# A change to a kernel

A Trainium2 kernel in Tile for eight cores. Each change is traced through the code before it is run; then its result is given, and at the end why.

## The inputs

From the reference program:

~~~python
D_MODEL = 1024
BATCH = 1
SEQ = 256
DEPTH = 1
C_CONV = D_MODEL
K_CONV = 31
HEAD_DIM = 64
N_HEADS = D_MODEL // HEAD_DIM
N_KV_HEADS = N_HEADS // 8
GROUP = N_HEADS // N_KV_HEADS
WINDOW = 128
Q_BLOCK = 128
N_EXPERTS = 32
TOP_K = 4
D_FF = D_MODEL
SWIGLU_LIMIT = 7.0
SWIGLU_ALPHA = 1.702
MOE_BLOCK = 128
EPS = 1e-5
N_GLU = 2 * C_CONV
N_Q = N_HEADS * HEAD_DIM
N_KV = N_KV_HEADS * HEAD_DIM
N_GATE = 2 * D_MODEL
N_IN = N_GLU + N_Q + 2 * N_KV + N_GATE
kernel_name = "hybrid_conformer_swa_sink_alibi_moe"
_drawn_inputs = setup_float32
def setup_float32(seed: int = 0) -> dict:
    key = jax.random.key(0)
    ks = jax.random.split(key, 26)
    f = jnp.float32
    nrm = lambda k, shape, s: jax.random.normal(k, shape, f) * s
    D, F, E = D_MODEL, D_FF, N_EXPERTS
    return {
        "x": nrm(ks[0], (BATCH, SEQ, D), 1.0),
        "g_mix": 1.0 + nrm(ks[1], (D,), 0.05),
        "w_in": nrm(ks[2], (D, N_IN), D ** -0.5),
        "b_in": nrm(ks[3], (N_IN,), 0.02),
        "conv_w": nrm(ks[4], (K_CONV, C_CONV), K_CONV ** -0.5),
        "conv_b": nrm(ks[5], (C_CONV,), 0.02),
        "conv_ln_g": 1.0 + nrm(ks[6], (C_CONV,), 0.05),
        "conv_ln_b": nrm(ks[7], (C_CONV,), 0.02),
        "w_conv_out": nrm(ks[8], (C_CONV, D), C_CONV ** -0.5),
        "b_conv_out": nrm(ks[9], (D,), 0.02),
        "attn_sinks": nrm(ks[10], (N_HEADS,), 0.5),
        "w_attn_out": nrm(ks[11], (N_Q, D), N_Q ** -0.5),
        "b_attn_out": nrm(ks[12], (D,), 0.02),
        "w_out": nrm(ks[13], (D, D), D ** -0.5),
        "g_ffn": 1.0 + nrm(ks[14], (D,), 0.05),
        "w_router": nrm(ks[15], (D, E), D ** -0.5),
        "b_router": nrm(ks[16], (E,), 0.01),
        "w_gate": nrm(ks[17], (E, D, F), D ** -0.5),
        "b_gate": nrm(ks[18], (E, F), 0.02),
        "w_up": nrm(ks[19], (E, D, F), D ** -0.5),
        "b_up": nrm(ks[20], (E, F), 0.02),
        "w_down": nrm(ks[21], (E, F, D), F ** -0.5),
        "b_down": nrm(ks[22], (E, D), 0.02),
        "g_final": 1.0 + nrm(ks[23], (D,), 0.05),
    }
def setup_float32(seed=0):
    import zlib
    import numpy as np
    out = dict(_drawn_inputs(seed))
    spreads = {}
    factors = {'conv_ln_b': 3.074, 'b_gate': 6.501, 'b_up': 8.0, 'b_down': 6.139}
    for name, (base, spread) in spreads.items():
        noise = np.random.default_rng([zlib.crc32(name.encode()), seed]).standard_normal(out[name].shape)
        drawn = base * np.exp(spread * noise) if base else spread * noise
        out[name] = __import__('jax').numpy.asarray(drawn.astype(out[name].dtype))
    for name, factor in factors.items():
        out[name] = (out[name] * factor).astype(out[name].dtype)
    return out
def setup_inputs():
    return {k: jnp.asarray(v).astype(jnp.bfloat16) for k, v in setup_float32(0).items()}
~~~

## The kernel

This version passes the check below.

~~~python
from contextlib import ExitStack
from concourse import mybir
import concourse.bass as bass
import numpy as np
BF = mybir.dt.bfloat16
F32 = mybir.dt.float32
ALU = mybir.AluOpType
ACT = mybir.ActivationFunctionType
AX = mybir.AxisListType
ENG = mybir.EngineType
G8 = [list(range(8))]
EIGHT = ("core_a", "core_b", "hbm")
CAP = 64
NBUF = 7
NBUF2 = 3
DEPTH = 4
W2 = (7, 8, 9)
EPS = 1e-5
def input_shard_spec():
    v8 = (EIGHT,)
    return {
        "conv_b": v8, "conv_ln_g": v8, "conv_ln_b": v8, "b_conv_out": v8, "b_attn_out": v8,
        "conv_w": (None, EIGHT),
        "w_conv_out": (None, EIGHT), "w_attn_out": (None, EIGHT), "w_out": (EIGHT, None),
        "w_gate": (EIGHT, None, None), "w_up": (EIGHT, None, None), "w_down": (EIGHT, None, None),
        "b_gate": (EIGHT, None), "b_up": (EIGHT, None), "b_down": (EIGHT, None),
        "attn_sinks": (EIGHT,),
    }
def kernel(tc, ins, outs):
    nc = tc.nc
    V, S, P, T, Y = nc.vector, nc.scalar, nc.gpsimd, nc.tensor, nc.sync
    slopes_np = np.array([[-(2.0 ** (-(i + 1) / 2.0)) for i in range(16)]], dtype=np.float32)
    slopes_d = nc.inline_tensor(slopes_np, name="slopes_d")
    def row(ap):
        return ap.rearrange("(o n) -> o n", o=1)
    with ExitStack() as es:
        sb = es.enter_context(tc.sbuf_pool(name="sb", bufs=1))
        wp = es.enter_context(tc.tile_pool(name="wts", bufs=NBUF))
        pp = es.enter_context(tc.psum_pool(name="ps", bufs=8))
        late = es.enter_context(ExitStack())
        early_cm = tc.sbuf_pool(name="early", bufs=1)
        early = early_cm.__enter__()
        es.enter_context(tc.manual_schedule(engines={ENG.PE, ENG.DVE, ENG.Activation, ENG.Pool, ENG.SP}))
        STAG = dict(xg="ug", rv2="og", fin="hfa", ysb="part", part2="rv", x3="sg0", hfb="OT", ob="OT", rmoj="u10", rmfj="u10",
                    hTf="u11", wrf="sg1", g4="aT1", sli="aT0")
        ETAG = dict(wca="x", junk2="hT", sc="dg", gt="wkk", st="pT", dgr="e6", t0="e1", za="e1", tb="e2", sq="e3", vsb="e3b", w1="e4", w2="e5", qw="e1", kw="e2", gw0="e2", gw1="e5",
                    t1="e1", d_="e4", th="e5", dd="e6", yy="dg", dgv="e2")
        def tl(shape, dt=BF, name=None):
            return sb.tile(shape, dt, name=name, tag=STAG.get(name, name))
        def el(shape, dt=BF, name=None):
            return early.tile(shape, dt, name=name, tag=ETAG.get(name, name))
        def ps(name):
            return pp.tile([128, 512], F32, tag="ps", name=name)
        def psb(name):
            return pp.tile([128, 1024], BF, tag="ps", name=name)
        onf = tl([128, 128], F32, name="onf")
        V.memset(onf[:], 1.0 / 1024.0)
        stg = tl([8, 512], F32, name="stg")
        ug = tl([128, 8, 256], name="ug")
        og = tl([128, 8, 256], name="og")
        rv = tl([128, 8, 256], name="rv")
        hfa = tl([128, 2, 1024], name="hfa")
        Wa = tl([128, 2, 32], F32, name="Wa")
        prev = []
        def paced(out, in_, depth=DEPTH):
            d = Y.dma_start(out=out, in_=in_)
            if depth and len(prev) >= depth:
                tc.add_manual_dep(d.ins, prev[-depth].ins.name, mybir.DependencyInfo(mybir.DependencyClass.Sync, mybir.DependencyReason.DATA), reason="pace")
            prev.append(d)
        x = el([128, 2, 1024], name="x")
        xd = ins["x"][0].rearrange("(t p) d -> p t d", p=128)
        b_in = ins["b_in"]
        rowa = tl([50, 128], name="rowa")
        rowb = tl([44, 128], name="rowb")
        wi = ins["w_in"].rearrange("(k p) n -> p k n", p=128)
        wz = el([128, 8, 6, 128], name="wz")
        wo = el([128, 1024], name="wo")
        for t in range(2):
            Y.dma_start(out=x[:, t, :], in_=xd[:, t, :])
        Y.dma_start(out=rowa[42:50, :], in_=ins["g_mix"].rearrange("(j n) -> j n", j=8))
        Y.dma_start(out=rowa[0:42, :], in_=b_in.rearrange("(j n) -> j n", j=42))
        Y.dma_start(out=rowb[0:31, :], in_=ins["conv_w"][:, :])
        Y.dma_start(out=rowb[31:32, :], in_=row(ins["conv_b"]))
        pid = nc.partition_id()
        c128 = pid * 128
        kv = pid // 4
        for j, off in ((0, 0), (1, 1024)):
            S.dma_start(out=wz[:, :, j, :], in_=wi[:, :, bass.ds(c128 + off, 128)])
        wkk = el([128, 8, 128], name="wkk")
        Y.dma_start(out=wkk[:, :, 0:64], in_=wi[:, :, bass.ds(kv * 64 + 3072, 64)])
        Y.dma_start(out=wz[:, :, 2, :], in_=wi[:, :, bass.ds(c128 + 2048, 128)])
        Y.dma_start(out=wz[:, :, 3, 64:128], in_=wi[:, :, bass.ds(kv * 64 + 3200, 64)])
        for j, off in ((4, 3328), (5, 4352)):
            paced(wz[:, :, j, :], wi[:, :, bass.ds(c128 + off, 128)])
        iop = el([128, 128], F32, name="iop")
        P.iota(iop[:], [[1, 128]], base=0, channel_multiplier=-1, allow_small_or_imprecise_dtypes=True)
        mh = tl([128, 2], F32, name="mh")
        V.memset(mh[:], -0.5)
        wrm = tl([128, 2], F32, name="wrm")
        S.activation(wrm[:], mh[:, 0:2], ACT.Tanh)
        onb = tl([128, 128], name="onb")
        V.memset(onb[:], 1.0)
        idb = tl([128, 128], name="idb")
        V.tensor_scalar(idb[:], iop[:], 0.0, None, ALU.is_equal)
        idf = tl([128, 128], F32, name="idf")
        V.tensor_scalar(idf[:], iop[:], 0.0, None, ALU.is_equal)
        on1 = tl([128, 128], F32, name="on1")
        V.memset(on1[:], 1.0)
        u = el([128, 286], name="u")
        V.memset(u[:, 0:30], 0.0)
        def warm(n):
            p_ = ps("warm")
            for i in range(2 * n):
                T.matmul(p_[:, 0:128], onb[:], onb[:], start=True, stop=True)
        kb = tl([128, 1], name="kb")
        for h in range(2):
            P.dma_start(out=kb[h * 64:(h + 1) * 64, :], in_=b_in[3072:3200].rearrange("(n o) -> n o", o=1)[bass.ds(kv * 64, 64), :])
        slp = tl([128, 2], F32, name="slp")
        P.dma_start(out=slp[:], in_=slopes_d[:, bass.ds(pid * 2, 2)].broadcast_to([128, 2]))
        dst = el([128, 384], F32, name="dst")
        P.iota(dst[:, 0:128], [[-1, 128]], base=0, channel_multiplier=1, allow_small_or_imprecise_dtypes=True)
        P.iota(dst[:, 128:384], [[-1, 256]], base=128, channel_multiplier=1, allow_small_or_imprecise_dtypes=True)
        with tc.collective(replica_groups=G8, shared_outs=[stg[:], ug[:], og[:], rv[:], hfa[:], Wa[:]], sems=9) as cc:
            warm(10)
            ss = tl([128, 2], F32, name="ss")
            junk = el([128, 1024], name="junk2")
            V.scalar_tensor_tensor(junk[:], x[:, 0, :], 1.0, x[:, 0, :], ALU.mult, ALU.mult, accum_out=ss[:, 0:1])
            S.activation(junk[:], x[:, 1, :], ACT.Square, accum_out=ss[:, 1:2])
            pts = [psb(f"hTp{k2}") for k2 in range(4)]
            def xt(t):
                for k in range(8):
                    T.transpose(pts[k // 2][:, (k % 2) * 256 + t * 128: (k % 2) * 256 + (t + 1) * 128], x[:, t, k * 128:(k + 1) * 128], idb[:])
            xt(0)
            pr = psb("pr")
            T.transpose(pr[:, 0:50], rowa[:], idb[0:50, 0:50])
            xt(1)
            cv = tl([128, 50], F32, name="cv")
            V.tensor_copy(cv[:], pr[:, 0:50])
            hT = el([128, 8, 256], name="hT")
            rs = tl([128, 2], F32, name="rs")
            for k2 in range(4):
                if k2 < 2:
                    V.tensor_tensor(hT[:, 2 * k2:2 * k2 + 2, :], pts[k2][:, 0:512].rearrange("p (a b) -> p a b", a=2),
                                    cv[:, 42 + 2 * k2:44 + 2 * k2].unsqueeze(2).broadcast_to([128, 2, 256]), ALU.mult)
                    if k2 == 0:
                        V.tensor_scalar(rs[:], ss[:], 1.0 / 1024.0, EPS, ALU.mult, ALU.add)
                else:
                    for kk in range(2):
                        k = k2 * 2 + kk
                        S.activation(hT[:, k, :], pts[k2][:, kk * 256:(kk + 1) * 256], ACT.Copy, scale=cv[:, 42 + k:43 + k])
            P.tensor_tensor(rs[:], rs[:], mh[:, 0:2], ALU.pow)
            def zmm(j, name):
                p_ = ps(name)
                for k in range(8):
                    T.matmul(p_[:, 0:256], wz[:, k, j, :], hT[:, k, :], start=(k == 0), stop=(k == 7))
                return p_
            prw = psb("prw")
            T.transpose(prw[:, 0:32], rowb[0:32, :], idb[0:32, 0:32])
            cw = tl([128, 32], F32, name="cw")
            V.tensor_scalar(cw[:, 0:31], prw[:, 0:31], 0.5, None, ALU.mult)
            V.tensor_copy(cw[:, 31:32], prw[:, 31:32])
            cb = tl([128, 5], F32, name="cb")
            V.tensor_copy(cb[:, 0:3], cv[:, 0:24].rearrange("p (j e) -> p j e", e=8)[:, :, bass.ds(pid, 1)])
            V.tensor_copy(cb[:, 3:5], cv[:, 26:42].rearrange("p (j e) -> p j e", e=8)[:, :, bass.ds(pid, 1)])
            hb = tl([128, 5], F32, name="hb")
            V.tensor_scalar(hb[:], cb[:], 0.5, None, ALU.mult)
            pa = zmm(0, "pglua")
            dgr = el([128, 2, 128], F32, name="dgr")
            for t in range(2):
                V.tensor_scalar(dgr[:, t, :], idf[:], rs[:, t:t + 1], None, ALU.mult)
            prb = ps("prb")
            T.matmul(prb[:, 0:256], on1[:], dgr[:].rearrange("p a b -> p (a b)"), start=True, stop=True)
            rb = el([128, 256], F32, name="rb")
            pb = zmm(1, "pglub")
            dg = el([128, 31, 128], name="dg")
            def diag(eng, lo, hi):
                for k in range(lo, hi):
                    if eng is S:
                        S.activation(dg[:, k, :], idb[:], ACT.Copy, scale=cw[:, k:k + 1])
                    else:
                        eng.tensor_scalar(dg[:, k, :], idb[:], cw[:, k:k + 1], None, ALU.mult)
            diag(V, 0, 5)
            diag(S, 8, 11)
            diag(P, 14, 20)
            S.copy(rb[:], prb[:, 0:256])
            w1 = el([128, 256], F32, name="w1")
            V.tensor_tensor(w1[:], pa[:, 0:256], rb[:], ALU.mult)
            za = el([128, 256], F32, name="za")
            S.activation(za[:], w1[:], ACT.Identity, bias=cb[:, 0:1])
            w2 = el([128, 256], F32, name="w2")
            V.tensor_tensor(w2[:], pb[:, 0:256], rb[:], ALU.mult)
            tb = el([128, 256], F32, name="tb")
            S.activation(tb[:], w2[:], ACT.Tanh, bias=hb[:, 1:2], scale=0.5)
            diag(V, 5, 8)
            diag(S, 11, 14)
            V.scalar_tensor_tensor(u[:, 30:286], tb[:], 1.0, za[:], ALU.add, ALU.mult)
            diag(V, 20, 31)
            P.tensor_copy(wkk[:, :, 64:128], wkk[:, :, 0:64])
            pc = ps("pconv")
            for k in range(31):
                T.matmul(pc[:, 0:256], dg[:, k, :], u[:, k:k + 256], start=(k == 0), stop=(k == 30))
            P.affine_select(dst[:, 0:128], dst[:, 0:128], [[-1, 128]], ALU.is_ge, 1e30, base=0, channel_multiplier=1)
            P.affine_select(dst[:, 128:384], dst[:, 128:384], [[-1, 256]], ALU.is_ge, 1e30, base=128, channel_multiplier=1)
            P.affine_select(dst[:, 128:384], dst[:, 128:384], [[1, 256]], ALU.is_ge, 1e30, base=-1, channel_multiplier=-1)
            snk = tl([128, 2], name="snk")
            P.dma_start(out=snk[:], in_=row(ins["attn_sinks"]).broadcast_to([128, 2]))
            bv = tl([128, 64], name="bv")
            P.dma_start(out=bv[:], in_=row(b_in[3200:3328])[:, bass.ds(kv * 64, 64)].broadcast_to([128, 64]))
            rowc = tl([12, 128], name="rowc")
            for i, nm in enumerate(("conv_ln_g", "conv_ln_b", "b_conv_out", "b_attn_out")):
                P.dma_start(out=rowc[i:i + 1, :], in_=row(ins[nm]))
            P.dma_start(out=rowc[4:12, :], in_=ins["g_ffn"].rearrange("(j n) -> j n", j=8))
            vsb = el([128, 256], name="vsb")
            V.tensor_scalar(vsb[:], pc[:, 0:256], cw[:, 31:32], None, ALU.add)
            sq = el([128, 256], name="sq")
            S.activation(sq[:], vsb[:], ACT.Square)
            st = el([1, 512], F32, name="st")
            pst = [ps("pstat0"), ps("pstat1")]
            T.matmul(pst[0][0:1, 0:256], onb[:, 0:1], vsb[:], start=True, stop=True)
            T.matmul(pst[1][0:1, 0:256], onb[:, 0:1], sq[:], start=True, stop=True)
            V.tensor_copy(st[:, 0:256], pst[0][0:1, 0:256])
            S.copy(st[:, 256:512], pst[1][0:1, 0:256])
            inc = cc.remote_dma_broadcast_einops(stg[:], st[:], remote_sem=cc.sems[0], repeat="R p f -> S (R p) f")
            cc.wait_inc(cc.sems[0], inc, acquire=[stg[:]])
            wca = el([128, 2, 8, 128], name="wca")
            for i, nm in enumerate(("w_conv_out", "w_attn_out")):
                paced(wca[:, i, :, :], ins[nm].rearrange("(k p) n -> p k n", p=128))
            paced(wo[:], ins["w_out"][:, :])
            pk = ps("pk")
            for k in range(8):
                T.matmul(pk[:, 0:256], wkk[:, k, :], hT[:, k, :], start=(k == 0), stop=(k == 7))
            kbf = tl([128, 1], F32, name="kbf")
            V.tensor_copy(kbf[:], kb[:])
            kw = el([128, 256], F32, name="kw")
            V.tensor_tensor(kw[:], pk[:, 0:256], rb[:], ALU.mult)
            kT = el([128, 256], name="kT")
            V.tensor_scalar(kT[:], kw[:], kbf[:], None, ALU.add)
            pq = zmm(2, "pq")
            qw = el([128, 256], F32, name="qw")
            V.tensor_tensor(qw[:], pq[:, 0:256], rb[:], ALU.mult)
            qT = el([128, 256], name="qT")
            V.tensor_scalar(qT[:], qw[:], cb[:, 2:3], 0.125, ALU.add, ALU.mult)
            pv = ps("pv")
            vv = el([128, 2, 64], name="vv")
            for t in range(2):
                for k in range(8):
                    T.matmul(pv[:, t * 64:(t + 1) * 64], hT[:, k, t * 128:(t + 1) * 128], wz[:, k, 3, 64:128], start=(t + k == 0), stop=(t == 1 and k == 7))
            sc = el([128, 2, 384], F32, name="sc")
            mx = tl([128, 2, 2], F32, name="mx")
            for hd in range(2):
                p_ = ps(f"psc{hd}")
                r = slice(hd * 64, hd * 64 + 64)
                T.matmul(p_[:, 0:128], qT[r, 0:128], kT[r, 0:128], start=True, stop=False)
                T.matmul(p_[:, 128:384], qT[r, 128:256], kT[r, 0:256], start=False, stop=True)
                V.scalar_tensor_tensor(sc[:, hd, :], dst[:], slp[:, hd:hd + 1], p_[:, 0:384], ALU.mult, ALU.add)
            snf = tl([128, 2, 1], F32, name="snf")
            nm_ = tl([128, 2, 2], F32, name="nm_")
            ee = tl([128, 2, 2], F32, name="ee")
            V.tensor_reduce(mx[:, :, 0:1], sc[:, :, 0:128], AX.X, ALU.max)
            V.tensor_copy(snf[:, :, 0], snk[:])
            V.tensor_reduce(mx[:, :, 1:2], sc[:, :, 128:384], AX.X, ALU.max)
            for t in range(2):
                V.scalar_tensor_tensor(vv[:, t, :], pv[:, t * 64:(t + 1) * 64], rs[:, t:t + 1], bv[:], ALU.mult, ALU.add)
            V.tensor_tensor(mx[:], mx[:], snf[:].broadcast_to([128, 2, 2]), ALU.max)
            V.tensor_scalar(nm_[:], mx[:], -1.0, None, ALU.mult)
            V.tensor_tensor(ee[:], nm_[:], snf[:].broadcast_to([128, 2, 2]), ALU.add)
            sm = tl([128, 2, 2], F32, name="sm")
            pe = el([128, 2, 384], name="pe")
            for hd in range(2):
                for n, sl in ((0, slice(0, 128)), (1, slice(128, 384))):
                    S.activation(pe[:, hd, sl], sc[:, hd, sl], ACT.Exp, bias=nm_[:, hd, n:n + 1], accum_out=sm[:, hd, n:n + 1])
            S.activation(ee[:], ee[:], ACT.Exp)
            gt = el([128, 2, 256], F32, name="gt")
            gw = [zmm(4, "pgate0")]
            pm = ps("pmean")
            for t in range(2):
                for i in range(2):
                    T.matmul(pm[:, t * 2 + i:t * 2 + i + 1], stg[:, i * 256 + t * 128:i * 256 + (t + 1) * 128], onf[0:8, 0:1], start=(t + i == 0), stop=(t + i == 2))
            pmb = ps("pmb")
            T.matmul(pmb[:, 0:256], onf[0:8, :], stg[:, 0:256], start=True, stop=True)
            pr2 = psb("pr2")
            T.transpose(pr2[:, 0:12], rowc[:], idb[0:12, 0:12])
            gw.append(zmm(5, "pgate1"))
            va = tl([128, 2], F32, name="va")
            pmv = pm[:, 0:4].rearrange("p (t i) -> p i t", t=2)
            vm = tl([128, 2], F32, name="vm")
            V.tensor_copy(vm[:], pmv[:, 0, :])
            V.tensor_tensor(va[:], vm[:], vm[:], ALU.mult)
            V.scalar_tensor_tensor(va[:], pmv[:, 1, :], EPS, va[:], ALU.add, ALU.subtract)
            P.tensor_tensor(va[:], va[:], mh[:], ALU.pow)
            cl = tl([128, 14], F32, name="cl")
            V.tensor_copy(cl[:, 0:12], pr2[:, 0:12])
            V.tensor_scalar(cl[:, 12:14], pr2[:, 0:2], 0.5, None, ALU.mult)
            t0 = el([128, 256], F32, name="t0")
            V.tensor_scalar(t0[:], pc[:, 0:256], cw[:, 31:32], None, ALU.add)
            V.tensor_tensor(t0[:], t0[:], pmb[:, 0:256], ALU.subtract)
            dgv = el([128, 2, 128], F32, name="dgv")
            for t in range(2):
                V.tensor_scalar(dgv[:, t, :], idf[:], va[:, t:t + 1], None, ALU.mult)
            T.matmul(pmb[:, 256:512], on1[:], dgv[:].rearrange("p a b -> p (a b)"), start=True, stop=True)
            V.tensor_tensor(sm[:], sm[:], ee[:], ALU.add)
            V.reciprocal(sm[:], sm[:])
            for hd in range(2):
                for n, sl in ((0, slice(0, 128)), (1, slice(128, 384))):
                    V.tensor_scalar(pe[:, hd, sl], pe[:, hd, sl], sm[:, hd, n:n + 1], None, ALU.mult)
            d_ = el([128, 256], F32, name="d_")
            V.tensor_tensor(d_[:], t0[:], pmb[:, 256:512], ALU.mult)
            dd = el([128, 256], F32, name="dd")
            V.tensor_scalar(dd[:], d_[:], cl[:, 12:13], cl[:, 13:14], ALU.mult, ALU.add)
            th = el([128, 256], F32, name="th")
            S.activation(th[:], dd[:], ACT.Tanh)
            pT = el([128, 2, 3, 128], name="pT")
            for hd in range(2):
                p_ = psb(f"ppT{hd}")
                for b in range(3):
                    T.transpose(p_[:, b * 128:(b + 1) * 128], pe[:, hd, b * 128:(b + 1) * 128], idb[:])
                pt_ = p_[:, 0:384].rearrange("p (a b) -> p a b", a=3)
                if hd == 0:
                    V.tensor_copy(pT[:, hd, :, :], pt_)
                else:
                    S.copy(pT[:, hd, :, :], pt_)
            uT = el([128, 256], name="uT")
            V.scalar_tensor_tensor(uT[:], th[:], 1.0, dd[:], ALU.add, ALU.mult)
            incu = cc.remote_dma_broadcast_einops(ug[:], uT[:], remote_sem=cc.sems[1], repeat="R p f -> S p R f")
            po = ps("po")
            for hd in range(2):
                r = slice(hd * 64, hd * 64 + 64)
                T.matmul(po[r, 0:128], vv[:, 0, :], pT[:, hd, 0, :], start=True, stop=False)
                T.matmul(po[r, 128:256], vv[:, 0, :], pT[:, hd, 1, :], start=False, stop=False)
                T.matmul(po[r, 128:256], vv[:, 1, :], pT[:, hd, 2, :], start=False, stop=True)
            oT = el([128, 256], name="oT")
            V.tensor_copy(oT[:], po[:, 0:256])
            inco = cc.remote_dma_broadcast_einops(og[:], oT[:], remote_sem=cc.sems[2], repeat="R p f -> S p R f")
            cc.wait_inc(cc.sems[1], incu, acquire=[ug[:]])
            cc.wait_inc(cc.sems[2], inco, acquire=[og[:]])
            for i in range(2):
                g_ = el([128, 256], F32, name=f"gw{i}")
                V.tensor_tensor(g_[:], gw[i][:, 0:256], rb[:], ALU.mult)
                S.activation(gt[:, i, :], g_[:], ACT.Tanh, bias=hb[:, 3 + i:4 + i], scale=0.5)
                S.activation(gt[:, i, :], gt[:, i, :], ACT.Copy, bias=0.5, scale=0.5)
            xo = tl([128, 256], name="xo")
            wr = tl([128, 8, 32], name="wr")
            br = tl([32, 32], name="br")
            g4 = tl([4, 2, 256], name="g4")
            bgu = tl([128, 3, 4, 128], name="bgu")
            V.memset(bgu[:], 0.0)
            for t in range(2):
                P.dma_start(out=xo[t * 64:(t + 1) * 64, :], in_=xd[:, t, :][bass.ds(pid * 16, 16), :].rearrange("p (q f) -> (p q) f", q=4))
            P.dma_start(out=wr[:], in_=ins["w_router"].rearrange("(k p) n -> p k n", p=128))
            P.dma_start(out=br[:], in_=row(ins["b_router"]).broadcast_to([32, 32]))
            for i, nm in enumerate(("g_ffn", "g_final")):
                P.dma_start(out=g4[:, i, :], in_=ins[nm].rearrange("(q f) -> q f", q=4))
            sli = tl([4, 128], F32, name="sli")
            P.iota(sli[:].rearrange("p (a b) -> p a b", b=4), [[0, 32], [1, 4]], base=0, channel_multiplier=-1, allow_small_or_imprecise_dtypes=True)
            blk = tl([128, 128], F32, name="blk")
            P.affine_select(blk[:].rearrange("p (a b) -> p a b", b=4), onf[:].rearrange("p (a b) -> p a b", b=4),
                            [[-4, 32], [0, 4]], ALU.is_ge, 0.0, base=0, channel_multiplier=1)
            P.affine_select(blk[:].rearrange("p (a b) -> p a b", b=4), blk[:].rearrange("p (a b) -> p a b", b=4),
                            [[4, 32], [0, 4]], ALU.is_ge, 0.0, base=3, channel_multiplier=-1)
            wrf = tl([128, 8, 32], F32, name="wrf")
            P.tensor_tensor(wrf[:], wr[:], cl[:, 4:12].unsqueeze(2).broadcast_to([128, 8, 32]), ALU.mult)
            brf = tl([32, 32], F32, name="brf")
            P.tensor_copy(brf[:], br[:])
            io64 = tl([128, CAP], F32, name="io64")
            P.iota(io64[:], [[1, CAP]], base=1, channel_multiplier=0, allow_small_or_imprecise_dtypes=True)
            upt = tl([128, 128], name="upt")
            V.tensor_scalar(upt[:], iop[:], 0.0, None, ALU.is_gt)
            warm(8)
            yy = el([128, 2, 256], F32, name="yy")
            for i, a_ in enumerate((ug, og)):
                p_ = ps(f"py{i}")
                for r in range(8):
                    T.matmul(p_[:, 0:256], wca[:, i, r, :], a_[:, r, :], start=(r == 0), stop=(r == 7))
                V.scalar_tensor_tensor(yy[:, i, :], p_[:, 0:256], cl[:, 2 + i:3 + i], gt[:, i, :], ALU.add, ALU.mult)
            yT = el([128, 256], name="yT")
            V.tensor_tensor(yT[:], yy[:, 0, :], yy[:, 1, :], ALU.add)
            part = tl([128, 2048], name="part")
            incs = []
            for t in range(2):
                for hf_ in range(2):
                    p_ = ps(f"px{t}{hf_}")
                    T.matmul(p_[:], yT[:, t * 128:(t + 1) * 128], wo[:, hf_ * 512:(hf_ + 1) * 512], start=True, stop=True)
                    o_ = part[:, t * 1024 + hf_ * 512: t * 1024 + (hf_ + 1) * 512]
                    if hf_ == 0:
                        V.tensor_copy(o_, p_[:])
                    else:
                        S.copy(o_, p_[:])
                inc = cc.remote_dma_broadcast_einops(rv[t * 64:(t + 1) * 64, :, :], part[:, t * 1024:(t + 1) * 1024], remote_sem=cc.sems[3 + t], rearrange="R (S p) (q f) -> S (p q) R f", sizes=dict(q=4))
                incs.append(inc)
            for t in range(2):
                cc.wait_inc(cc.sems[3 + t], incs[t], acquire=[rv[t * 64:(t + 1) * 64, :, :]])
            sel = tl([4, 128], name="sel")
            V.tensor_scalar(sel[:], sli[:], 0.0, None, ALU.is_equal)
            pgq = ps("pgq")
            T.matmul(pgq[:], sel[:], g4[:].rearrange("p a b -> p (a b)"), start=True, stop=True)
            gq = tl([128, 2, 256], name="gq")
            V.tensor_copy(gq[:].rearrange("p a b -> p (a b)"), pgq[:])
            sft = tl([128, 8, CAP], name="sft")
            for i, nm in enumerate(("b_gate", "b_up", "b_down")):
                P.dma_start(out=bgu[0:8, i, :, :], in_=ins[nm].rearrange("e (t f) -> t e f", t=8))
            P.tensor_scalar(bgu[0:8, 2, :, :], bgu[0:8, 2, :, :], 2.0, None, ALU.mult)
            warm(12)
            p2 = ps("px2")
            for r in range(8):
                T.matmul(p2[:, 0:256], idb[:], rv[:, r, :], start=(r == 0), stop=(r == 7))
            x2 = tl([128, 256], F32, name="x2")
            V.tensor_tensor(x2[:], p2[:, 0:256], xo[:], ALU.add)
            def sumsq(src, nm):
                s1 = tl([128, 1], F32, name=nm + "s")
                jk = tl([128, 256], F32, name=nm + "j")
                S.activation(jk[:], src, ACT.Square, accum_out=s1[:])
                return s1
            def rstd(pz, n, nm):
                r1 = tl([n, 1], F32, name=nm)
                V.tensor_scalar(r1[:], pz, EPS, None, ALU.add)
                P.tensor_tensor(r1[:], r1[:], mh[0:n, 0:1], ALU.pow)
                return r1
            s1 = sumsq(x2[:], "rmf")
            pht = ps("pht")
            for j in range(2):
                T.transpose(pht[:, j * 128:(j + 1) * 128], x2[:, j * 128:(j + 1) * 128], idf[:])
            hTf = tl([128, 2, 4, 32], F32, name="hTf")
            V.tensor_copy(hTf[:], pht[:, 0:256].rearrange("p (j a q) -> p j q a", j=2, q=4))
            pz = ps("pz")
            T.matmul(pz[0:32, 0:1], blk[:].rearrange("p (a b) -> p a b", b=4)[:, :, 0], s1[:], start=True, stop=True)
            pz2 = ps("pz2")
            T.matmul(pz2[:, 0:1], blk[:], s1[:], start=True, stop=True)
            r32 = rstd(pz[0:32, 0:1], 32, "r32")
            r128 = rstd(pz2[:, 0:1], 128, "r128")
            pl = ps("plog")
            for q in range(4):
                for j in range(2):
                    T.matmul(pl[0:32, 0:32], hTf[:, j, q, :], wrf[:, q * 2 + j, :], start=(q + j == 0), stop=(q == 3 and j == 1))
            lg = tl([32, 32], F32, name="lg")
            V.scalar_tensor_tensor(lg[:], pl[0:32, 0:32], r32[:], brf[:], ALU.mult, ALU.add)
            m8 = tl([32, 8], F32, name="m8")
            V.max(m8[:], lg[:])
            nmx = tl([32, 1], F32, name="nmx")
            V.tensor_scalar(nmx[:], m8[:, 0:1], -1.0, None, ALU.mult)
            ex = tl([32, 32], F32, name="ex")
            S.activation(ex[:], lg[:], ACT.Exp, bias=nmx[:])
            hfb = tl([128, 256], name="hfb")
            V.scalar_tensor_tensor(hfb[:], x2[:], r128[:], gq[:, 0, :], ALU.mult, ALU.mult)
            inch = [cc.remote_dma_broadcast_einops(hfa[:, t, :], hfb[t * 64:(t + 1) * 64, :], remote_sem=cc.sems[5 + t], repeat="R (p q) f -> S (R p) (q f)", sizes=dict(q=4)) for t in range(2)]
            sl_ = tl([32, 1], F32, name="sl_")
            ew = tl([32, 32], F32, name="ew")
            V.scalar_tensor_tensor(ew[:], lg[:], m8[:, 3:4], ex[:], ALU.is_ge, ALU.mult, accum_out=sl_[:])
            V.reciprocal(sl_[:], sl_[:])
            V.tensor_scalar(ew[:], ew[:], sl_[:], None, ALU.mult)
            incw = [cc.remote_dma_broadcast_einops(Wa[:, t, :], ew[t * 16:(t + 1) * 16, :], remote_sem=cc.sems[7 + t], repeat="R p e -> S (R p) e") for t in range(2)]
            for t in range(2):
                cc.wait_inc(cc.sems[5 + t], inch[t], acquire=[hfa[:, t, :]])
            for t in range(2):
                cc.wait_inc(cc.sems[7 + t], incw[t], acquire=[Wa[:, t, :]])
            warm(14)
            V.tensor_scalar(sft[:], iop[:, 0:8].unsqueeze(2).broadcast_to([128, 8, CAP]), 0.0, None, ALU.is_equal)
        early_cm.__exit__(None, None, None)
        wp2 = late.enter_context(tc.tile_pool(name="wts2", bufs=NBUF2, reuse_waits="tile"))
        wt = {}
        def stream(e, nm):
            t_ = (wp2 if len(wt) in W2 else wp).tile([128, 8, 1024], BF, tag="w", name=f"{nm}{e}")
            src = ins[nm][e].rearrange("(k p) n -> p k n", p=128)
            for k in range(8):
                paced(t_[:, k, :], src[:, k, :])
            wt[(e, nm)] = t_
        for e in range(4):
            stream(e, "w_gate")
            stream(e, "w_up")
            if e:
                stream(e - 1, "w_down")
        stream(3, "w_down")
        Wl = tl([128, 2, 4], F32, name="Wl")
        mk = tl([128, 2, 4], name="mk")
        V.tensor_scalar(mk[:], Wa[:, :, bass.ds(pid * 4, 4)], 0.0, None, ALU.is_gt)
        V.tensor_copy(Wl[:], Wa[:, :, bass.ds(pid * 4, 4)])
        pp_ = ps("ppos")
        T.matmul(pp_[:, 0:4], upt[:], mk[:, 0, :], start=True, stop=False)
        T.matmul(pp_[:, 4:8], onb[:], mk[:, 0, :], start=False, stop=False)
        T.matmul(pp_[:, 4:8], upt[:], mk[:, 1, :], start=False, stop=True)
        pos = tl([128, 2, 4], F32, name="pos")
        V.scalar_tensor_tensor(pos[:], pp_[:, 0:8].rearrange("p (t e) -> p t e", t=2), 1.0, mk[:], ALU.add, ALU.mult)
        O = tl([128, 8, CAP], name="O")
        V.tensor_tensor(O[:], io64[:].unsqueeze(1).broadcast_to([128, 8, CAP]), pos[:].rearrange("p t e -> p (t e)").unsqueeze(2).broadcast_to([128, 8, CAP]), ALU.is_equal)
        xg = tl([128, 8, 4 * CAP], name="xg")
        for k2 in range(4):
            p_ = ps(f"pg{k2}")
            for kk in range(2):
                k = k2 * 2 + kk
                for t in range(2):
                    T.matmul(p_[:, kk * 256:(kk + 1) * 256], hfa[:, t, k * 128:(k + 1) * 128],
                             O[:, t * 4:(t + 1) * 4, :].rearrange("p e s -> p (e s)"), start=(t == 0), stop=(t == 1))
            o_ = xg[:, k2 * 2:k2 * 2 + 2, :].rearrange("p a b -> p (a b)")
            if k2 % 2 == 0:
                V.tensor_copy(o_, p_[:])
            else:
                S.copy(o_, p_[:])
        OW = tl([128, 8, CAP], name="OW")
        hw = tl([128, 8], F32, name="hw")
        V.tensor_scalar(hw[:], Wl[:].rearrange("p t e -> p (t e)"), 0.5, None, ALU.mult)
        P.tensor_tensor(OW[:], O[:], hw[:].unsqueeze(2).broadcast_to([128, 8, CAP]), ALU.mult)
        ysb = tl([128, 2, 1024], name="ysb")
        aTs = {}
        def gate_up(e):
            pgu = []
            for i, nm in enumerate(("w_gate", "w_up")):
                w_ = wt[(e, nm)]
                p_ = ps(f"p{nm}{e}")
                T.matmul(p_[:], bgu[:, i, e, :], sft[:].rearrange("p a b -> p (a b)"), start=True, stop=False)
                for k in range(8):
                    for ft in range(8):
                        o_ = p_[:, ft * 64:(ft + 1) * 64]
                        T.matmul(o_, w_[:, k, ft * 128:(ft + 1) * 128], xg[:, k, e * CAP:(e + 1) * CAP], start=False, stop=(k == 7 and ft == 7))
                pgu.append(p_)
            g1 = sb.tile([128, 512], BF, tag=f"g1{e % 2}", name=f"g1_{e}")
            V.tensor_scalar(g1[:], pgu[0][:], 7.0, None, ALU.min)
            sg = sb.tile([128, 512], BF, tag=f"sg{e % 2}", name=f"sg_{e}")
            S.activation(sg[:], g1[:], ACT.Tanh, scale=0.851)
            u1 = sb.tile([128, 512], BF, tag=f"u1{e % 2}", name=f"u1_{e}")
            V.tensor_scalar(u1[:], pgu[1][:], 7.0, -7.0, ALU.min, ALU.max)
            V.scalar_tensor_tensor(g1[:], u1[:], 1.0, g1[:], ALU.add, ALU.mult)
            aT = sb.tile([128, 8, CAP], BF, tag=f"aT{e % 2}", name=f"aT_{e}")
            V.scalar_tensor_tensor(aT[:].rearrange("p a b -> p (a b)"), sg[:], 1.0, g1[:], ALU.add, ALU.mult)
            aTs[e] = aT
        yTs = {}
        def down(e):
            wd = wt[(e, "w_down")]
            p_ = ps(f"pyt{e}")
            T.matmul(p_[:], bgu[:, 2, e, :], sft[:].rearrange("p a b -> p (a b)"), start=True, stop=False)
            for k in range(8):
                for dt in range(8):
                    T.matmul(p_[:, dt * 64:(dt + 1) * 64], wd[:, k, dt * 128:(dt + 1) * 128], aTs[e][:, k, :], start=False, stop=(k == 7 and dt == 7))
            yt = sb.tile([128, 8, CAP], BF, tag=f"sg{e % 2}", name=f"yt{e}")
            S.copy(yt[:].rearrange("p a b -> p (a b)"), p_[:])
            yTs[e] = yt
        def turn(e):
            r = slice((e % 2) * 64, (e % 2) * 64 + 64)
            p_ = psb(f"pyr{e}")
            for dt in range(8):
                T.transpose(p_[r, dt * 128:(dt + 1) * 128], yTs[e][:, dt, :], idb[:])
            V.tensor_copy(ysb[r, e // 2, 0:512], p_[r, 0:512])
            S.copy(ysb[r, e // 2, 512:1024], p_[r, 512:1024])
        def down_last():
            e = 3
            wd = wt[(e, "w_down")]
            r = slice(64, 128)
            py = [ps(f"pyd{e}{hf_}") for hf_ in range(2)]
            for dt in range(8):
                T.matmul(py[dt // 4][r, (dt % 4) * 128:(dt % 4 + 1) * 128], sft[:, dt, :], bgu[:, 2, e, :], start=(dt % 4 == 0), stop=False)
            for ft in range(8):
                for hf_ in range(2):
                    T.matmul(py[hf_][r, :], aTs[e][:, ft, :], wd[:, ft, hf_ * 512:(hf_ + 1) * 512], start=False, stop=(ft == 7))
            V.tensor_copy(ysb[r, e // 2, 0:512], py[0][r, :])
            S.copy(ysb[r, e // 2, 512:1024], py[1][r, :])
        gate_up(0)
        pow_ = psb("pow")
        for pr_ in range(2):
            for t in range(2):
                T.transpose(pow_[:, (pr_ * 2 + t) * 128:(pr_ * 2 + t + 1) * 128],
                            OW[:, t * 4 + pr_ * 2: t * 4 + pr_ * 2 + 2, :].rearrange("p e s -> p (e s)"), idb[:])
        OT = tl([128, 2, 2, 128], name="OT")
        V.tensor_copy(OT[:].rearrange("p a b c -> p (a b c)"), pow_[:, 0:512])
        gate_up(1)
        down(0)
        gate_up(2)
        turn(0)
        down(1)
        gate_up(3)
        turn(1)
        down(2)
        part2 = tl([128, 2048], name="part2")
        rv2 = tl([128, 8, 256], name="rv2")
        fin = tl([128, 2, 1024], name="fin")
        with tc.collective(replica_groups=G8, shared_outs=[rv2[:], fin[:]], sems=4) as cc:
            pcb = {}
            for t in range(2):
                for hf_ in range(2):
                    cs = slice(hf_ * 512, (hf_ + 1) * 512)
                    p_ = ps(f"pcb{t}{hf_}")
                    T.matmul(p_[:], OT[:, 0, t, :], ysb[:, 0, cs], start=True, stop=False)
                    pcb[(t, hf_)] = p_
            turn(2)
            down_last()
            incs = []
            for t in range(2):
                for hf_ in range(2):
                    cs = slice(hf_ * 512, (hf_ + 1) * 512)
                    p_ = pcb[(t, hf_)]
                    T.matmul(p_[:], OT[:, 1, t, :], ysb[:, 1, cs], start=False, stop=True)
                    o_ = part2[:, t * 1024 + hf_ * 512: t * 1024 + (hf_ + 1) * 512]
                    if hf_ == 0:
                        V.tensor_copy(o_, p_[:])
                    else:
                        S.copy(o_, p_[:])
                incs.append(cc.remote_dma_broadcast_einops(rv2[t * 64:(t + 1) * 64, :, :], part2[:, t * 1024:(t + 1) * 1024], remote_sem=cc.sems[t], rearrange="R (S p) (q f) -> S (p q) R f", sizes=dict(q=4)))
            for t in range(2):
                cc.wait_inc(cc.sems[t], incs[t], acquire=[rv2[t * 64:(t + 1) * 64, :, :]])
            p3 = ps("px3")
            T.matmul(p3[:, 0:256], idf[:], x2[:], start=True, stop=False)
            warm(7)
            for r in range(8):
                T.matmul(p3[:, 0:256], idb[:], rv2[:, r, :], start=False, stop=(r == 7))
            ob = tl([128, 256], name="ob")
            s1 = sumsq(p3[:, 0:256], "rmo")
            pz3 = ps("pz3")
            T.matmul(pz3[:, 0:1], blk[:], s1[:], start=True, stop=True)
            r3 = rstd(pz3[:, 0:1], 128, "r3")
            V.scalar_tensor_tensor(ob[:], p3[:, 0:256], r3[:], gq[:, 1, :], ALU.mult, ALU.mult)
            incs = [cc.remote_dma_broadcast_einops(fin[:, t, :], ob[t * 64:(t + 1) * 64, :], remote_sem=cc.sems[2 + t], repeat="R (p q) f -> S (R p) (q f)", sizes=dict(q=4)) for t in range(2)]
            for t in range(2):
                cc.wait_inc(cc.sems[2 + t], incs[t], acquire=[fin[:, t, :]])
        for t in range(2):
            Y.dma_start(out=outs[0][0][t * 128:(t + 1) * 128, :], in_=fin[:, t, :])
~~~

## The check

Each version is built for the chip and then run in the instruction-level simulator with its race detector on. The run must end, and the outputs must be finite and agree with the reference within bounds. A version can fail by a data race, a semaphore race, a deadlock, NaN or inf, wrong values, a read of memory that it has not written, or a refusal by the build. The simulator fills memory that was never written with NaN and refuses most reads of bytes that still belong to an earlier tile. Tile gives a tile its slot at its first write; tiles of one tag take their slots in the order in which the code first writes them, while other ready work may be reordered; a deadlock over slots is found when the kernel is built.

## Change 1, to the kernel above

~~~diff
--- before.py
+++ after.py
@@ -11,6 +11,7 @@
 G8 = [list(range(8))]
 EIGHT = ("core_a", "core_b", "hbm")
 CAP = 64
+OVF_ENGINES = (ENG.PE, ENG.DVE, ENG.Activation, ENG.Pool)
 NBUF = 7
 NBUF2 = 3
 DEPTH = 4
@@ -41,7 +42,7 @@
         early_cm = tc.sbuf_pool(name="early", bufs=1)
         early = early_cm.__enter__()
         es.enter_context(tc.manual_schedule(engines={ENG.PE, ENG.DVE, ENG.Activation, ENG.Pool, ENG.SP}))
-        STAG = dict(xg="ug", rv2="og", fin="hfa", ysb="part", part2="rv", x3="sg0", hfb="OT", ob="OT", rmoj="u10", rmfj="u10",
+        STAG = dict(ov="ug", hO="og", aO="rv", gO="u10", sO="sg0", uO="u11", xg="ug", rv2="og", fin="hfa", ysb="part", part2="rv", x3="sg0", hfb="OT", ob="OT", rmoj="u10", rmfj="u10",
                     hTf="u11", wrf="sg1", g4="aT1", sli="aT0")
         ETAG = dict(wca="x", junk2="hT", sc="dg", gt="wkk", st="pT", dgr="e6", t0="e1", za="e1", tb="e2", sq="e3", vsb="e3b", w1="e4", w2="e5", qw="e1", kw="e2", gw0="e2", gw1="e5",
                     t1="e1", d_="e4", th="e5", dd="e6", yy="dg", dgv="e2")
@@ -551,7 +552,16 @@
                     T.matmul(py[hf_][r, :], aTs[e][:, ft, :], wd[:, ft, hf_ * 512:(hf_ + 1) * 512], start=False, stop=(ft == 7))
             V.tensor_copy(ysb[r, e // 2, 0:512], py[0][r, :])
             S.copy(ysb[r, e // 2, 512:1024], py[1][r, :])
+        pcn = ps("pcn")
+        T.matmul(pcn[0:1, 0:8], onb[:, 0:1], mk[:].rearrange("p t e -> p (t e)"), start=True, stop=True)
+        cn = tl([1, 8], F32, name="cn")
+        V.tensor_copy(cn[:], pcn[0:1, 0:8])
+        V.tensor_tensor(cn[:, 0:4], cn[:, 0:4], cn[:, 4:8], ALU.add)
+        V.tensor_reduce(cn[:, 4:5], cn[:, 0:4], AX.X, ALU.max)
+        cni = tl([1, 1], mybir.dt.int32, name="cni")
+        V.tensor_copy(cni[:], cn[:, 4:5])
         gate_up(0)
+        most = nc.values_load(cni[:], engines=OVF_ENGINES, min_val=0, max_val=256)
         pow_ = psb("pow")
         for pr_ in range(2):
             for t in range(2):
@@ -566,6 +576,53 @@
         down(1)
         gate_up(3)
         turn(1)
+        ov = tl([128, 2, 1024], name="ov")
+        P.memset(ov[:], 0.0)
+        with tc.If(most > CAP):
+            Wov = tl([128, 2, 4], F32, name="Wov")
+            V.scalar_tensor_tensor(Wov[:], pos[:], CAP + 0.5, Wl[:], ALU.is_gt, ALU.mult)
+            V.tensor_scalar(Wov[:], Wov[:], 0.5, None, ALU.mult)
+            hO = tl([128, 8, 256], name="hO")
+            for k2 in range(4):
+                p_ = psb(f"phO{k2}")
+                for kk in range(2):
+                    for t in range(2):
+                        k = k2 * 2 + kk
+                        T.transpose(p_[:, kk * 256 + t * 128:kk * 256 + (t + 1) * 128], hfa[:, t, k * 128:(k + 1) * 128], idb[:])
+                V.tensor_copy(hO[:, 2 * k2:2 * k2 + 2, :].rearrange("p a b -> p (a b)"), p_[:, 0:512])
+            aO = tl([128, 8, 256], name="aO")
+            for e in range(4):
+                ow = []
+                for nm in ("w_gate", "w_up", "w_down"):
+                    w_ = wp.tile([128, 8, 1024], BF, tag="w", name=f"o{nm}{e}")
+                    P.dma_start(out=w_[:], in_=ins[nm][e].rearrange("(k p) n -> p k n", p=128))
+                    ow.append(w_)
+                for ft in range(8):
+                    pq_ = []
+                    for i in range(2):
+                        p_ = ps(f"pO{i}{e}{ft}")
+                        T.matmul(p_[:, 0:256], bgu[:, i, e, :], sft[:, ft, 0:1].broadcast_to([128, 256]), start=True, stop=False)
+                        for k in range(8):
+                            T.matmul(p_[:, 0:256], ow[i][:, k, ft * 128:(ft + 1) * 128], hO[:, k, :], start=False, stop=(k == 7))
+                        pq_.append(p_)
+                    gO = tl([128, 256], name="gO")
+                    V.tensor_scalar(gO[:], pq_[0][:, 0:256], 7.0, None, ALU.min)
+                    sO = tl([128, 256], name="sO")
+                    S.activation(sO[:], gO[:], ACT.Tanh, scale=0.851)
+                    uO = tl([128, 256], name="uO")
+                    V.tensor_scalar(uO[:], pq_[1][:, 0:256], 7.0, -7.0, ALU.min, ALU.max)
+                    V.scalar_tensor_tensor(gO[:], uO[:], 1.0, gO[:], ALU.add, ALU.mult)
+                    V.scalar_tensor_tensor(aO[:, ft, :], sO[:], 1.0, gO[:], ALU.add, ALU.mult)
+                for t in range(2):
+                    for hf_ in range(2):
+                        p_ = ps(f"pOd{e}{t}{hf_}")
+                        for dt in range(4):
+                            for c in range(2):
+                                T.matmul(p_[c * 64:(c + 1) * 64, dt * 128:(dt + 1) * 128], sft[:, hf_ * 4 + dt, :], bgu[:, 2, e, :], start=(dt == 0), stop=False)
+                        for ft in range(8):
+                            T.matmul(p_[:], aO[:, ft, t * 128:(t + 1) * 128], ow[2][:, ft, hf_ * 512:(hf_ + 1) * 512], start=False, stop=(ft == 7))
+                        o_ = ov[:, t, hf_ * 512:(hf_ + 1) * 512]
+                        V.scalar_tensor_tensor(o_, p_[:], Wov[:, t, e:e + 1], o_, ALU.mult, ALU.add)
         down(2)
         part2 = tl([128, 2048], name="part2")
         rv2 = tl([128, 8, 256], name="rv2")
@@ -576,7 +633,8 @@
                 for hf_ in range(2):
                     cs = slice(hf_ * 512, (hf_ + 1) * 512)
                     p_ = ps(f"pcb{t}{hf_}")
-                    T.matmul(p_[:], OT[:, 0, t, :], ysb[:, 0, cs], start=True, stop=False)
+                    T.matmul(p_[:], idb[:], ov[:, t, cs], start=True, stop=False)
+                    T.matmul(p_[:], OT[:, 0, t, :], ysb[:, 0, cs], start=False, stop=False)
                     pcb[(t, hf_)] = p_
             turn(2)
             down_last()
~~~

### Trace

1. The hunks, in order.
   - `OVF_ENGINES` names PE, DVE, Activation and Pool.
   - `STAG` gains `ov`→"ug", `hO`→"og", `aO`→"rv", `gO`→"u10", `sO`→"sg0", `uO`→"u11", in the one-slot pool `sb`.
   - Before and after `gate_up(0)`: a count in PSUM tile `pcn`, small tiles `cn` [1,8] and `cni` [1,1] int32, and `values_load` into `most`.
   - After `turn(1)`: `P.memset(ov[:], 0.0)`, then `tc.If(most > CAP)` with `Wov`, `hO`, `aO`, twelve `wp` tiles of tag "w", and many "ps" tiles.
   - In the second collective: a matmul of `idb` with `ov` opens each `pcb` group, and the `OT[:, 0, t, :]` matmul becomes `start=False`.

2. The count. `mk` [128,2,4] BF is written by `V.tensor_scalar(mk[:], ...)` and already read by the `ppos` matmuls. `T.matmul(pcn[0:1, 0:8], onb[:, 0:1], mk...)` contracts 128 partitions into one row of 8 sums. `cn[:, 0:4]` adds both token halves (columns 0-3 are t=0, 4-7 are t=1), then column 4 takes the maximum, and the copy to `cni` makes it int32. Column 4 is overwritten only after the add has read it. The largest possible count is 256, which equals `max_val=256`. Values are exact in fp32. Every byte read was written under its name.

3. Do the four engines see the value before it is written? `cni` is a tracked tile and `values_load` reads it, so a wait on the V copy is generated on each engine. V itself depends only on `pcn`, issued on PE before `gate_up(0)`. No cycle. Instructions inside the `If` use T, V, S and P, and the weight loads are `P.dma_start`; no `Y` instruction sits inside. The four loaded engines cover the body.

4. The tags of `sb`, in writing order.
   - "ug": `ug`, `xg`, `ov`. `xg` is last read in `gate_up(3)`, which precedes the memset.
   - "og": `og`, `hO`, `rv2`. "rv": `rv`, `aO`, `part2`. The new tiles' last reads are inside the `If`, before the later ones are written.
   - "u10": `u1_2` is consumed in `gate_up(2)`; `rmoj` comes after the `If`. "u11": `u1_3` is consumed in `gate_up(3)`.
   - "sg0": `sg_0`, `yt0`, `sg_2`, then `sO`, then `yt2` in `down(2)`. `sg_2` is consumed in `gate_up(2)`.
   
   Could a holder be released only after the `If`? For `sg_2` the write waits for the transposes of `turn(0)`, and for `sg_3` those of `turn(1)`; both precede the `If`. `hfa` stays until the `If`'s transposes and `fin` follows. These tags close.

5. Sizes. `ov`, `hO` and `aO` are 4096 bytes a partition, the same as `ug`, `og` and `rv`; `gO`, `sO`, `uO` are 512 bytes in 1024-byte slots. Only `cn`, `cni`, `Wov` are new, 32 bytes each after padding, 96 bytes. The base total lies near the limit, so it is added: `wp` 7 × 16384 = 114688, `wp2` 3 × 16384 = 49152, `sb` about 47400, together about 211240. The Trainium skill's SBUF page leaves about 208 KiB = 212992. Slack is about 1750 bytes, so 96 fit. With `early` (about 48700) in place of `wp2` the total is about 210800, also inside.

6. The weight slots. Stream indices are gate0 0, up0 1, gate1 2, up1 3, down0 4, gate2 5, up2 6, down1 7, gate3 8, up3 9, down2 10, down3 11. Indices 7, 8, 9 go to `wp2`; 0-6 fill the seven slots of `wp`, and 10 and 11 reuse the slots of gate0 and up0. At the `If`, down2 and down3 are still due in `down(2)` and `down_last`, both after it. Does the body need their slots? Five are free: those of gate1, up1, down0, gate2 and up2, whose readers are all issued before the `If`. Trip e=0 takes three. Trip e=1 takes two, and its third tile, `ow_down1`, needs a sixth. Under a strict rotation that sixth is down2's slot, whose reader comes after the block: a cycle. Slots, however, are handed out from a free pool, and the e=0 tiles are last read in trip 0, so `ow_gate0` has a free slot by then. Live overflow tiles number at most five during prefetch, three in use. Trips e=2 and e=3 repeat this. With a free pool it closes; a rotating allocator would be the main danger.

7. PSUM in the body. `phO` is BF, four transposes of 128 columns at 0, 128, 256, 384: even, aligned runs, as the skill's PSUM page wants for two-byte transposes. `pO`: the bias matmul has `start=True`, then eight accumulate, with the last stopping. `bgu[:, i, e, :]` is nonzero only on rows 0-7, and `sft[:, ft, 0:1]` is 1 only at partition ft, so the result is the bias at ft*128+f for every token. The broadcast is a free-dimension step of 0 on a moving operand.

8. `pOd`: for dt=0, c=0 and c=1 each start, on partitions 0-63 and 64-127. The skill's PSUM page says a starting matmul clears the bank over the quadrants it writes, so c=1 leaves quadrants 0-1 alone. For dt=1..3 the bits are clear and the bias overwrites. The eight full-width matmuls then add. Columns 0:512 are covered: 4 × 128. One bank of fp32. At most two `pO` tiles are live together, out of eight slots.

9. Values. `Wov` keeps weights with `pos` above 64.5, while `O` matches 1 to 64, so the two sets are disjoint. The factor 0.5 matches the doubled activation and the doubled `b_down`. `V.scalar_tensor_tensor(o_, p_[:], Wov..., o_, ...)` takes one PSUM and one SBUF tensor, which is legal for V. `ov` was zeroed before the block, so the skipped path also has data.

10. The merge. `T.matmul(p_[:], idb[:], ov[:, t, cs], start=True, stop=False)` writes token rows of tile t, the layout `OT[:, 0, t, :]` gives. The next matmul accumulates. Four `pcb` banks stay open, `turn(2)` takes one and `down_last` two: seven of eight, unchanged. `ov` is read on both paths and is zero when the branch is skipped.

11. Is the branch taken? 256 tokens with 4 of 32 experts give 32 per expert on average, against 64; the base drops anything above 64 and passes. Either path adds a correct remainder, so results should not worsen.

12. Synchronisation around the `If`. It has no collective inside, and the pacing of `Y` DMAs links only `Y` entries. Pending down2 and down3 loads depend on PE reads of gate0 and up0, long before. P's loads inside the block wait only on earlier PE reads or on reads inside it.

13. Weighing. No certain fault was found. The riskiest access is the sixth overflow weight tile in trip e=1; allocation from free slots, with `ow_gate0` finished in trip 0, closes it. If that failed, it would be a slot deadlock at build. The forecast is a pass.

Verdict before the run: it passes the check (chance of passing: 68 in 100).

### Result

The version deadlocked.

~~~text
concourse.bass_interp.DeadlockException: Deadlock detected!
Tile ow_gate0_1682 (needed by I-1652, BassTileConditionalBlock from kernel.py::581) is waiting for a slot of tag 'w' of pool 'wts' (bufs=7); only 2 of that tag's slots are held (by w_down2_840, w_down3_849), but this control-flow block can't start until as many are free as its body uses.
If the tiles on a line above must be live at the same time, raise bufs= for their tag or give some of them another tag.
Core 0, ins I-2891, InstMatmult from kernel.py::529 deadlocked waiting for instruction I-1652, BassTileConditionalBlock from kernel.py::581 to start in instruction I-2891
Core 0, ins I-2891, InstMatmult from kernel.py::529 deadlocked waiting for instruction I-2873, InstMatmult from kernel.py::621 to start in instruction I-2891
Core 0, ins I-2892, InstMatmult from kernel.py::532 deadlocked waiting for instruction I-2891, InstMatmult from kernel.py::529 to start in instruction I-2892
Core 0, ins I-2892, InstMatmult from kernel.py::532 deadlocked waiting for instruction I-2873, InstMatmult from kernel.py::621 to start in instruction I-2892
Core 0, ins I-2893, InstMatmult from kernel.py::532 deadlocked waiting for instruction I-2891, InstMatmult from kernel.py::529 to start in instruction I-2893
Core 0, ins I-2893, InstMatmult from kernel.py::532 deadlocked waiting for instruction I-2873, InstMatmult from kernel.py::621 to start in instruction I-2893
Core 0, ins I-2893, InstMatmult from kernel.py::532 deadlocked waiting for instruction I-2892, InstMatmult from kernel.py::532 to start in instruction I-2893
Core 0, ins I-2894, InstMatmult from kernel.py::532 deadlocked waiting for instruction I-2893, InstMatmult from kernel.py::532 to start in instruction I-2894
Core 0, ins I-2894, InstMatmult from kernel.py::532 deadlocked waiting for instruction I-2873, InstMatmult from /op
~~~

## Trying a fix

The block at line 581, the `tc.If` added by change 1, cannot start until as many "w" slots of `wts` are free as its body uses. `w_down2` and `w_down3` hold two of seven, so five are free. Their readers, `down(2)` and `down_last`, follow the block; the message shows the matmuls of lines 529 and 532 waiting for it. Its body allocates a tile at each of 4 × 3 loads, twelve in all; its exact demand is not printed but must exceed five. Step 6 lets the sixth tile reuse a slot freed inside, but the block is admitted as a unit. One repair is to bound the demand at five or fewer. Three tiles created once and refilled each trip suffice. Moving `down(2)` ahead would still leave `w_down3` holding one. The body's other repeated tiles, `gO`, `sO`, `uO` and the PSUM ones, have no holder whose reader follows the block.

~~~diff
--- before.py
+++ after.py
@@ -592,10 +592,8 @@
                 V.tensor_copy(hO[:, 2 * k2:2 * k2 + 2, :].rearrange("p a b -> p (a b)"), p_[:, 0:512])
             aO = tl([128, 8, 256], name="aO")
+            ow = [wp.tile([128, 8, 1024], BF, tag="w", name=f"o{nm}") for nm in ("w_gate", "w_up", "w_down")]
             for e in range(4):
-                ow = []
-                for nm in ("w_gate", "w_up", "w_down"):
-                    w_ = wp.tile([128, 8, 1024], BF, tag="w", name=f"o{nm}{e}")
-                    P.dma_start(out=w_[:], in_=ins[nm][e].rearrange("(k p) n -> p k n", p=128))
-                    ow.append(w_)
+                for i, nm in enumerate(("w_gate", "w_up", "w_down")):
+                    P.dma_start(out=ow[i][:], in_=ins[nm][e].rearrange("(k p) n -> p k n", p=128))
                 for ft in range(8):
                     pq_ = []
~~~

The body now uses three "w" slots while five can be free, so the block can start. Each refill waits for the previous trip's matmul reads of the same tile, and those reads depend on no later load, so no cycle arises. No space is added. The remaining risk is a fault in the conditional body or around the second collective that the build had not reached, such as another slot demand. A pass is likely. Chance of passing: 77 in 100.

The patched version passed the check.

The run confirms that three "w" tiles let the block start, and that `gO`, `sO`, `uO` and the PSUM tiles could stay as they were; the patched version was not run on a chip. The patch cures the fault. It gives up loading the next expert's weights into further slots during the current trip.

## Why change 1 failed

Everything inside an `If` is scheduled as a discrete unit, so the slots for its body must be free before it starts, whatever the body would release on the way. In straight-line code a later tile can wait for an earlier reader by itself; here the wait falls on the whole block.

Before the change no block stood between the early `down2` and `down3` loads and their readers, so their early hold on two slots did no harm.

On a chip. The build stops while the instructions are being ordered, so no program exists and nothing reaches a chip.

The trace in hindsight. Step 6 went wrong. It counted five free slots and a sixth tile needed in trip e=1 correctly, then closed with "the e=0 tiles are last read in trip 0, so `ow_gate0` has a free slot by then". That reasons about slots freed inside the block, whereas the block has to be admitted first. Comparing the twelve `wp.tile` calls, unrolled, with the five free slots would have shown the risk.

Step 12 repeats it: "P's loads inside the block wait only on earlier PE reads or on reads inside it" leaves out the wait of the block itself. Step 13's "closes it" falls with step 6, though its "slot deadlock at build" named the right kind of failure. Step 8's "At most two `pO` tiles are live together" is too low, which did no harm: nothing keeps T from writing the next pair into free slots while V still reads the last one.

The order of the streams and the two holders in step 6 were right. So was step 4's "These tags close": the patched version still makes 32 tiles each of `gO`, `sO` and `uO` on one slot a tag, and it passes, because no holder of those slots has its reader after the block.

To carry over. When a change puts tile allocations inside a `tc.If`, list for each tag the tiles already holding slots whose readers come after the block. If there are any, compare the slots left with the tiles that the body makes, loops unrolled, and do not rely on reuse between trips to lower that number. Where it does not fit, one repair is to allocate once before the loop and refill the same tiles; more slots or another tag would also do where the space allows. A tag with no tile already holding a slot that is used in or after the block can be reused in the body, as `gO` is here, where each tile has its last read before the next is written.
